# A change to a kernel

A Trainium2 kernel in raw Bass. Each change is traced through the code before it is run; then its result is given, and at the end why.

## The inputs

From the reference program:

~~~python
D_MODEL = 2048
BATCH = 1
SEQ = 512
DEPTH = 1
N_META = 16
CHUNK = 64
N_HEADS_A = 8
HEAD_DIM_K = 128
HEAD_DIM_V = 128
QK_DIM = N_HEADS_A * HEAD_DIM_K
V_DIM = N_HEADS_A * HEAD_DIM_V
CONV_K = 4
POOL_WINDOWS = (2, 4, 8, 16)
N_POOL_GROUPS = 4
POOL_GROUP_DIM = 256
POOL_DIM = N_POOL_GROUPS * POOL_GROUP_DIM
FFN_DIM = -(-(8 * D_MODEL) // (3 * 256)) * 256
RMS_EPS = 1e-6
L2_EPS = 1e-6
IN_SIZES = (QK_DIM, QK_DIM, V_DIM, V_DIM, N_HEADS_A, N_HEADS_A, POOL_DIM, D_MODEL, D_MODEL)
IN_DIM = QK_DIM * 2 + V_DIM * 2 + N_HEADS_A * 2 + POOL_DIM + D_MODEL * 2
kernel_name = 'hybrid_gated_deltanet_multiscale_pool_block'
_drawn_inputs = setup_inputs
def setup_inputs(seed: int = 0) -> dict:
    key = jax.random.key(seed)
    ks = jax.random.split(key, 20)
    f32 = jnp.float32
    nrm = lambda k, shape, scale: jax.random.normal(k, shape, f32) * scale
    gain = lambda k, shape: 1.0 + 0.02 * jax.random.normal(k, shape, f32)
    dt_init = jnp.exp(jax.random.uniform(ks[5], (DEPTH, N_HEADS_A), f32, np.log(1e-3), np.log(1e-1)))
    return {
        'x': nrm(ks[0], (BATCH, SEQ, D_MODEL), 1.0),
        'meta_tokens': nrm(ks[1], (N_META, D_MODEL), 1.0),
        'norm_mix_w': gain(ks[2], (DEPTH, D_MODEL)),
        'w_in': nrm(ks[3], (DEPTH, D_MODEL, IN_DIM), D_MODEL ** -0.5),
        'conv_w': nrm(ks[4], (DEPTH, CONV_K, 2 * QK_DIM + V_DIM), CONV_K ** -0.5),
        'a_log': jnp.log(jax.random.uniform(ks[6], (DEPTH, N_HEADS_A), f32, 1.0, 16.0)),
        'dt_bias': dt_init + jnp.log(-jnp.expm1(-dt_init)),
        'o_norm_w': gain(ks[7], (DEPTH, HEAD_DIM_V)),
        'w_proj_a': nrm(ks[8], (DEPTH, V_DIM, D_MODEL), V_DIM ** -0.5),
        'pool_w': nrm(ks[9], (DEPTH, N_POOL_GROUPS, POOL_GROUP_DIM, POOL_GROUP_DIM), POOL_GROUP_DIM ** -0.5),
        'pool_scale': gain(ks[10], (DEPTH, POOL_DIM)),
        'w_proj_b': nrm(ks[11], (DEPTH, POOL_DIM, D_MODEL), POOL_DIM ** -0.5),
        'w_out': nrm(ks[12], (DEPTH, D_MODEL, D_MODEL), D_MODEL ** -0.5),
        'norm_ffn_w': gain(ks[13], (DEPTH, D_MODEL)),
        'w_ffn_gate': nrm(ks[14], (DEPTH, D_MODEL, FFN_DIM), D_MODEL ** -0.5),
        'w_ffn_up': nrm(ks[15], (DEPTH, D_MODEL, FFN_DIM), D_MODEL ** -0.5),
        'w_ffn_down': nrm(ks[16], (DEPTH, FFN_DIM, D_MODEL), FFN_DIM ** -0.5),
        'norm_final_w': gain(ks[17], (D_MODEL,)),
    }
def setup_inputs(seed=0):
    import zlib
    import numpy as np
    out = dict(_drawn_inputs(seed))
    spreads = {}
    factors = {'norm_mix_w': 3.821,
     'o_norm_w': 27.66,
     'pool_scale': 22.708,
     'norm_ffn_w': 14.935,
     'norm_final_w': 7.997}
    for name, (base, spread) in spreads.items():
        noise = np.random.default_rng([zlib.crc32(name.encode()), seed]).standard_normal(out[name].shape)
        drawn = base * np.exp(spread * noise) if base else spread * noise
        out[name] = __import__('jax').numpy.asarray(drawn.astype(out[name].dtype))
    for name, factor in factors.items():
        out[name] = (out[name] * factor).astype(out[name].dtype)
    return out
~~~

## The kernel

This version passes the check below. Parts that the changes do not touch are left out, as marked.

~~~python
from contextlib import ExitStack
from dataclasses import dataclass
import numpy as np
import concourse.bass as bass
from concourse import mybir
from concourse.alu_op_type import AluOpType as ALU
F32 = mybir.dt.float32
F32R = mybir.dt.float32r
ACT = mybir.ActivationFunctionType
AX = mybir.AxisListType
P = 128
META = 16
# ... lines 13 to 32 left out
UNIT = 256
# ... lines 34 to 61 left out
UNITS = 2 * PAIRS
STEADY = 4
A11, A12, S2, S1, S3, S4, A22 = range(7)
OUT_KAPPA, DN_KAPPA = (4, 4), (2, 4, 4, 4, 4, 4)
OUT_UNITS, DN_UNITS = 2 * len(OUT_KAPPA), 2 * len(DN_KAPPA)
ORDER = ("b11", "b21", "t2", "t1", "t3", "b22", "t4")
LAST_ORDER = ("b11", "b21", "t1", "t2", "b22", "t3", "t4")
H_11, H_12, H_22, H_21 = range(4)
READ = dict(b11=H_11, b21=H_11, t2=H_12, t1=H_22, t3=H_22, b22=H_12, t4=H_21)
COMBO = dict(b11=A11, b21=A12, t2=S2, t1=S1, t3=S3, b22=S4, t4=A22)
# ... lines 72 to 76 left out
class Rows:
    kappa: tuple
    b_bank: tuple
    group: int
    used: int
    sums: int
# ... lines 83 to 87 left out
    def units(self):
        return 2 * len(self.kappa)
    def first_pair(self, b):
        return sum(self.kappa[:b])
    def order(self, m):
        return LAST_ORDER if m == self.units() - 1 else ORDER
    def count(self, m, what):
        return 7 * m + self.order(m).index(what) + 1
OUT = Rows(OUT_KAPPA, (2, 2), G_OUT, G_OUT, 0, 0, (0,) * 6, (16,) * (TT + 1) + (0, 0), 0, 0)
DN = Rows(DN_KAPPA, (6, 2), HL0 + 4 * UNITS, USED0 + 7 * UNITS, 4 * OUT_UNITS, 7 * OUT_UNITS,
# ... lines 98 to 101 left out
x_diag x_turned x_weighted x_hi x_lo x_lo_v h_summed hi_ready lo_ready chunk_used a_done a_copied conv_step
# ... lines 103 to 110 left out
s_sum comb_sum comb_hi comb_lo comb_stored dn_t dn_read f_summed f_mean f_rms f_scaled out_stored t_done
evicted c_done silu ay_done hq_landed hq_first
""".split()
def hybrid_block(nc, x, meta_tokens, norm_mix_w, w_in, conv_w, a_log, dt_bias, o_norm_w, w_proj_a, pool_w,
                 pool_scale, w_proj_b, w_out, norm_ffn_w, w_ffn_gate, w_ffn_up, w_ffn_down, norm_final_w, out):
    ctx = ExitStack()
    with ctx:
        S = {n: ctx.enter_context(nc.semaphore(n)) for n in SEMAPHORES}
# ... lines 119 to 128 left out
        def place(name, shape, dtype=F32, at=None):
            size = int(np.prod(shape[1:])) * 4
            offset = top[0] if at is None else at
            if at is None:
# ... lines 133 to 294 left out
        def after(engine, name, count, before=0):
            if not (isinstance(count, int) and count <= 0):
                engine.wait_ge(S[name], before + count)
        def half_of(units, group):
            return HL0 + 4 * (units - 1) + group + 1
        BUFFERS = {"out": (out_raw, out_hi, out_lo, out_t1, out_t3, out_act, h),
                   "dn": (dn_raw, dn_hi, dn_lo, t1_buf, t3_buf, act_hl, hq)}
        def rows_buffers(st):
            return BUFFERS["out" if st is OUT else "dn"]
        def rows_block(st, m, i):
            x = 4 * m + i
            return rows_buffers(st)[0][x % 6], dn_landed[x % 6], st.raw_before[x % 6] + 16 * (x // 6 + 1)
# ... lines 307 to 310 left out
        def rows_bank(st, m, what):
            if what in ("t1", "b22"):
                return 4
            return st.b_bank[min(m, 1)] if what == "b21" else (0, 6)[m % 2]
        def rows_source(st, m, what):
            raws, _, _, t1, t3, _, _ = rows_buffers(st)
            return {"b11": rows_block(st, m, 0)[0], "t2": rows_block(st, m, 1)[0], "b21": rows_block(st, m, 2)[0],
                    "b22": rows_block(st, m, 3)[0], "t1": t1, "t4": t1, "t3": t3}[what]
# ... lines 319 to 335 left out
        sums = small[:, 40:56]
# ... lines 337 to 374 left out
        def _(sp):
            def load_x(u, src, rows):
                sp.dma_start(xt[u][0:rows, :], src).then_inc(x_landed[u], 16)
            def load(g, g_static, src, k):
                if not (isinstance(g, int) and g < SLOTS):
                    sp.wait_ge(S["lo_ready"], g - (SLOTS - 1))
                s = slot(g_static)
                sp.dma_start(raw[s][:].rearrange("p (k n) -> p k n", k=k), src).then_inc(landed[s], 16)
            for name, count in FREE.items():
                sp.sem_inc(S[name], count)
# ... lines 385 to 390 left out
                at += n
            for t in range(1, TT):
                load_x(t + 1, x_v[:, t, :], P)
            for c in range(4):
                load(c, c, w_in_v[:, c:KT:4, COL_K:COL_K + UNIT], 4)
            sp.dma_start(ab_raw[:, :, :], w_in_v[:, :, COL_AB:COL_AB + 2 * HEADS]).then_inc(S["ab_landed"], 16)
            sp.dma_start(alog_b[:, :], a_log[0].partition_broadcast(P)).then_inc(S["small_landed"], 16)
            sp.dma_start(dtb_b[:, :], dt_bias[0].partition_broadcast(P)).then_inc(S["small_landed"], 16)
            for first, end, col in ((1, N_KV, COL_K), (N_KV, N_A, -N_KV * UNIT)):
                with sp.Fori(first, end) as u:
                    for c in range(4):
                        load(G_A + 4 * u + c, c, w_in_v[:, c:KT:4, bass.ds(UNIT * u + col, UNIT)], 4)
            with sp.Fori(0, N_GATES) as u:
                for c in range(4):
                    load(G_GATES + 4 * u + c, c, w_in_v[:, c:KT:4, bass.ds(COL_GATES + UNIT * u, UNIT)], 4)
            with sp.Fori(0, N_POOL) as u:
                for c in range(4):
                    load(G_P + 4 * u + c, c, w_in_v[:, c:KT:4, bass.ds(COL_P + UNIT * u, UNIT)], 4)
            sp.wait_ge(S["state_ready"], 2 * CH + 1)
            sp.dma_start(poolw[:, :, :, :], pool_w[0].rearrange("g (k p) d -> p g k d", p=P)).then_inc(S["ab_landed"], 16)
            with sp.Fori(0, N_Z) as u:
                for c in range(4):
                    load(G_Z + 4 * u + c, c, w_in_v[:, c:KT:4, bass.ds(COL_Z + UNIT * u, UNIT)], 4)
            sp.wait_ge(S["gates_stored"], FREE["gates_stored"] + 16 * N_GATES)
            def merge_unit(u, first):
                for c in range(2):
                    load(G_MERGE + 4 * u + c, c, pa_v[:, 4 * c:4 * c + 4, bass.ds(UNIT * u, UNIT)], 4)
                for c in range(2):
                    load(G_MERGE + 4 * u + 2 + c, 2 + c, pb_v[:, 4 * c:4 * c + 4, bass.ds(UNIT * u, UNIT)], 4)
                if first:
                    sp.wait_ge(S["z_y"], FREE["z_y"] + 2 * N_Z)
                else:
                    sp.wait_ge(S["merged_sum"], FREE["merged_sum"] + 2 * u)
                sp.dma_start(gate_a[:, :, :], gates_v[:, bass.ds(2 * u, 2), :]).then_inc(ffn_landed[0], 16)
                sp.dma_start(gate_b[:, :, :], gates_v[:, bass.ds(KT + 2 * u, 2), :]).then_inc(ffn_landed[1], 16)
            def rows_load(st, m, i):
                v, b = (wo_v if st is OUT else fd_v), m // 2
                k0, k = st.first_pair(b), st.kappa[b]
                buf, sem, _ = rows_block(st, m, i)
                sp.dma_start(buf[:, 0:k, :], v[:, i // 2, k0:k0 + k, dn_cols(m % 2, i % 2)]).then_inc(sem, 16)
            def act_load(st, b, what):
                c, k0, k = COMBO[what], st.first_pair(b), st.kappa[b]
                buf = rows_buffers(st)[5][c]
                src = mg_dram if st is OUT else act_dram
                for hl in range(2):
                    sp.dma_start(buf[:, hl, 0:k, :].bitcast(F32),
                                 src[hl, (MG_OF if st is OUT else DRAM_OF)[c], k0:k0 + k].rearrange("k p t -> p k t")) \
                        .then_inc(act_landed[c], 16)
            def h_load(st, np_, places):
                for c in places:
                    t0, j = ((0, 0), (0, 1), (2, 1), (2, 0))[c]
                    dst = rows_buffers(st)[6][:, c, :, np_, :]
                    src = x_v[:, t0:t0 + 2, dn_cols(np_, j)] if st is OUT else h_dram[:, c, :, np_, :]
                    sp.dma_start(dst, src).then_inc(S[HQ_LANDED[np_]], 16)
            def rows_loads(st):
                for m in range(st.units()):
                    if st is OUT and m == 0:
                        sp.wait_ge(S["lo_ready"], st.group + st.count(m, "b11"))
                        rows_load(st, 1, 2)
                        sp.wait_ge(S["comb_stored"], MG_STORED)
                        act_load(st, 0, "t4")
                        sp.wait_ge(S["dn_t"], st.sums + 4)
                        sp.wait_ge(S["lo_ready"], st.group + st.count(m, "t2"))
                        rows_load(st, 1, 3)
                        h_load(st, 1, (H_11, H_12, H_22, H_21))
                        rows_load(st, 2, 0)
                        sp.wait_ge(S["lo_ready"], st.group + st.count(m, "b22"))
                        rows_load(st, 2, 1)
                        continue
                    if m + 1 < st.units():
                        sp.wait_ge(S["lo_ready"], st.group + st.count(m, "b11"))
                        rows_load(st, m + 1, 2)
                    reload = m % 2 == 1 and m + 1 < st.units()
                    def reload_act(q):
                        if reload:
                            b = (m + 1) // 2
                            sp.wait_ge(S["chunk_used"], st.used + 7 * m + q + 1)
                            if q == 0:
                                sp.wait_ge(S["comb_stored"], st.pairs_before + 32 * (st.first_pair(b) + st.kappa[b]))
                            act_load(st, b, ORDER[q])
                    reload_act(0)
                    if m + 1 < st.units():
                        sp.wait_ge(S["dn_t"], st.sums + 4 * m + 4)
                        sp.wait_ge(S["lo_ready"], st.group + st.count(m, "t2"))
                        rows_load(st, m + 1, 3)
                    if m + 2 < st.units():
                        rows_load(st, m + 2, 0)
                    reload_act(1)
                    reload_act(2)
                    if m + 2 < st.units():
                        sp.wait_ge(S["lo_ready"], st.group + st.count(m, "b22"))
                        rows_load(st, m + 2, 1)
                    for q in range(3, 7):
                        reload_act(q)
            merge_unit(0, True)
            sp.wait_ge(S["chunk_used"], G_MERGE)
            rows_load(OUT, 0, 0)
            rows_load(OUT, 0, 1)
            sp.wait_ge(S["zb_lo"], HEADS)
            rows_load(OUT, 0, 3)
            early = OUT_KAPPA[0] + 2
            with sp.Fori(1, early) as u:
                merge_unit(u, False)
            sp.wait_ge(S["comb_stored"], 32 * OUT_KAPPA[0])
            act_load(OUT, 0, "b21")
            act_load(OUT, 0, "t2")
            with sp.Fori(early, N_MERGE) as u:
                merge_unit(u, False)
            sp.wait_ge(S["lo_ready"], G_OUT)
            act_load(OUT, 0, "b11")
            rows_load(OUT, 0, 2)
            sp.wait_ge(S["chunk_used"], G_OUT - 2)
            h_load(OUT, 0, (H_11, H_12, H_22, H_21))
            sp.wait_ge(S["chunk_used"], G_OUT)
            act_load(OUT, 0, "t1")
            rows_load(OUT, 1, 0)
            act_load(OUT, 0, "t3")
            rows_load(OUT, 1, 1)
            sp.wait_ge(S["merged_sum"], FREE["merged_sum"] + 2 * N_MERGE)
            act_load(OUT, 0, "b22")
            rows_loads(OUT)
            def ffn_load(j, g):
                v = (fg_v, fu_v)[g]
                cols = slice(UNIT * j, UNIT * (j + 1)) if isinstance(j, int) else bass.ds(UNIT * j, UNIT)
                for half in range(2):
                    rows = slice(HEADS * half, HEADS * (half + 1))
                    sp.dma_start(fraw[g][:, rows, :], v[:, rows, cols]).then_inc(ffn_landed[g], 16)
            sp.wait_ge(S["dn_t"], 4 * OUT_UNITS)
            sp.wait_ge(S["lo_ready"], G_OUT + OUT.count(OUT_UNITS - 1, "b21"))
            sp.wait_ge(S["chunk_used"], G_OUT + OUT.count(OUT_UNITS - 1, "b11"))
            ffn_load(0, 0)
            for c, what, sem in ((H_11, "b21", "gates_stored"), (H_12, "b22", "gates_stored"), (H_22, "t3", "h_stored"),
                                 (H_21, "t4", "h_stored")):
                sp.wait_ge(S["dn_read"], OUT.count(OUT_UNITS - 1, what))
                sp.dma_start(h_dram[:, c], h[:, c]).then_inc(S[sem], 16)
            sp.wait_ge(S["s_sum"], 4)
            sp.wait_ge(S["x_lo"], X0 // 2 + 4)
            ffn_load(0, 1)
            with sp.Fori(1, PAIRS) as j:
                for g in range(2):
                    sp.wait_ge(S["lo_ready"], half_of(2 * j + g - 1, 3))
                    ffn_load(j, g)
            sp.wait_ge(S["gates_stored"], STORED0 + 32)
            sp.wait_ge(S["h_stored"], 32)
            sp.wait_ge(S["lo_ready"], half_of(UNITS - 1, 3))
            rows_load(DN, 0, 0)
            rows_load(DN, 0, 1)
            sp.wait_ge(S["lo_ready"], half_of(UNITS, 3))
            rows_load(DN, 0, 2)
            rows_load(DN, 0, 3)
            sp.wait_ge(S["comb_stored"], MG_STORED + 32 * DN_KAPPA[0])
            for q, what in enumerate(ORDER):
                sp.wait_ge(S["chunk_used"], USED0 + 7 * (UNITS - 1) + min(q // 2 + 1, 4))
                act_load(DN, 0, what)
            sp.wait_ge(S["chunk_used"], USED0 + 7 * UNITS - 1)
            h_load(DN, 0, (H_22, H_21))
            h_load(DN, 1, (H_11, H_12, H_22, H_21))
            sp.wait_ge(S["chunk_used"], USED0 + 7 * UNITS)
            rows_load(DN, 1, 0)
            rows_load(DN, 1, 1)
            rows_loads(DN)
# ... lines 552 to 560 left out
        def _(pool):
# ... lines 562 to 572 left out
            def rms_of(u, rows, total, ready, count):
                pool.wait_ge(S[ready], count)
# ... lines 575 to 645 left out
                pool.tensor_copy(bcur[hf], b_all[:, row, :].rearrange("p o h -> p (o h)")).then_inc(S["staged"], 1)
            def gdn_pool(n, hf, following):
                v = 2 * n + hf
                pool.wait_ge(S["norms_summed"], 2 * v + 2)
                pool.tensor_tensor(norm_r[:, GH:], norm_e[:, GH:], minus_half[:, 0:GH], ALU.pow) \
                    .then_inc(S["norms_ready"], 1)
                pool.wait_ge(S["g_differenced"], v + 1)
                pool.tensor_tensor(B[9][:], B[9][:], over_heads(cap[:]), ALU.add).then_inc(S["g_masked"], 1)
                pool.wait_ge(S["norms_ready"], v + 1)
                pool.wait_ge(S["decay_exp"], v + 1)
                pool.tensor_tensor(B[9][:], B[9][:], heads_of(norm_r[:, GH:]), ALU.mult).then_inc(S["decay_ready"], 1)
                pool.wait_ge(S["beta_k_ready"], v + 1)
                pool.wait_ge(S["nt_ready"], v + 1)
                def level_mask(l):
                    if l == 1:
                        pool.wait_ge(S["pt_ready"], v + 1)
                    elif l >= 2:
                        pool.wait_ge(S["x_ready"], LEVELS * v + l - 1)
                    pool.tensor_tensor(mask_buf[l % 2][:], over_heads(levels[:, l, :]), heads_of(beta_k), ALU.mult) \
                        .then_inc(S["mask_ready"], 1)
                pool.tensor_tensor(B[11][:], B[10][:], over_heads(strict[:]), ALU.mult).then_inc(S["z_masked"], 1)
                level_mask(0)
                level_mask(1)
                pool.wait_ge(S["n_turned"], v + 1)
                for l in range(LEVELS):
                    pool.wait_ge(S["z_ready"], (LEVELS + 1) * v + l + 1)
                    pool.tensor_tensor(kept[:], B[11][:], over_heads(keep[:, l, :]), ALU.mult).then_inc(S["z_kept"], 1)
                    if l + 2 < LEVELS:
                        level_mask(l + 2)
                    if l == 3 and following is not None:
                        stage(*following)
                pool.wait_ge(S["o_mean"], v + 1)
                pool.tensor_tensor(orms, omean, minus_half[:, 0:GH], ALU.pow).then_inc(S["o_rms"], 1)
            stage(0, 0)
            pool.wait_ge(S["qkv_ready"], FREE["qkv_ready"] + 2 * N_A)
            with pool.Fori(0, CH - 1) as n:
                gdn_pool(n, 0, (n, 1))
                gdn_pool(n, 1, (n + 1, 0))
            gdn_pool(CH - 1, 0, (CH - 1, 1))
            gdn_pool(CH - 1, 1, None)
            pool.wait_ge(S["state_ready"], 2 * CH + 1)
            step = [0]
            def chained(ins):
                step[0] += 1
                ins.then_inc(S["window_step"], 1)
                pool.wait_ge(S["window_step"], step[0])
            for i in range(HEADS):
                pool.wait_ge(S["p_copied"], FREE["p_copied"] + i + 1)
                g = i // 2
                src = p_in[:, i, :]
                for l in range(g + 1):
                    s = 1 << l
                    dst = win[l % 2]
                    chained(pool.tensor_tensor(dst[:, 2 * s - 1:TOK], src[:, 2 * s - 1:TOK], src[:, s - 1:TOK - s],
                                               ALU.add))
                    src = dst
                mean = win[(g + 1) % 2]
                chained(pool.tensor_scalar(mean[:, META:TOK], src[:, META:TOK], 1.0 / (2 << g), None, ALU.mult))
                chained(pool.tensor_tensor(pooled[:, i, :], mean[:, META:TOK], p_in[:, i, META:TOK], ALU.subtract))
            pool.memset(minus_half[:, 8:9], -0.5).then_inc(S["pooled_ready"], 1)
            with pool.Fori(0, N_MERGE) as u:
                for m in range(2):
                    pool.wait_ge(S["yb_gated"], FREE["yb_gated"] + 2 * u + m + 1)
                    after(pool, "comb_stored", 32 * u)
                    dst = mg[:, (M_A11, M_A12)[m]:(M_A21, M_A22)[m] + 1, :]
                    pool.tensor_tensor(dst, gate_a[:, m, :].rearrange("p (i n) -> p i n", i=2),
                                       gate_b[:, m, :].rearrange("p (i n) -> p i n", i=2), ALU.add) \
                        .then_inc(S["merged_sum"], 1)
# ... lines 714 to 719 stand in the diff
                    .then_inc(S["f_rms"], 1)
        @block.scalar
        def _(act):
            def split(g, g_static, whi=whi, wlo=wlo):
                s = slot(g_static)
                if isinstance(g, int):
                    act.wait_ge(landed[s], 16 * (g // SLOTS + 1))
                    if g >= SLOTS:
                        act.wait_ge(S["chunk_used"], g - (SLOTS - 1))
                else:
                    act.wait_ge(landed[s], 4 * (g - g_static % SLOTS) + 16)
                    act.wait_ge(S["chunk_used"], g - (SLOTS - 1))
                act.activation(whi[s][:], raw[s][:], ACT.Copy).then_inc(S["hi_ready"], 1)
            def square_tile(u):
                rows = META if u == 0 else P
                act.wait_ge(x_landed[u], 16)
                if u > 0:
                    act.wait_ge(S["x_squared"], u)
                act.activation(x_junk[0:rows, :], xt[u][0:rows, :], ACT.Square, accum_out=ssq[0:rows, u:u + 1]) \
                    .then_inc(S["x_squared"], 1)
            def hi_quads(u, ybuf, cols, n):
                for q in range(4):
                    act.wait_ge(S["x_weighted"], 4 * u + q + 1)
                    act.activation(hn_hi[:, 4 * q:4 * q + 4, cols], ybuf[q][:, :, 0:n], ACT.Copy).then_inc(S["x_hi"], 1)
            for u in range(3):
                square_tile(u)
            act.wait_ge(S["rows_turned"], 1)
            act.activation(vec_a[:], PS[:, 0, 0:CONV * 3 * HEADS], ACT.Copy).then_inc(S["vectors_ready"], 1)
            act.activation(vec_b[:], PS[:, 1, 0:2 * KT + HEADS + 1], ACT.Copy).then_inc(S["vectors_ready"], 1)
            for u in range(TT + 1):
                if 3 <= u + 2 <= TT:
                    square_tile(u + 2)
                hi_quads(u, xy, x_tokens(u), META if u == 0 else P)
                if u >= 2:
                    split(u - 2, u - 2)
            split(SLOTS - 1, SLOTS - 1)
            act.wait_ge(S["ab_landed"], 16)
            act.activation(ab_h, ab_raw[:], ACT.Copy).then_inc(S["ab_hi"], 1)
            def a_unit(u, q, beside=lambda c: None):
                for c in range(4):
                    beside(c)
                    if c == 3:
                        for m in range(2):
                            act.wait_ge(*unit_tile(m, "a_done", u, G_A + 4 * u + 3))
                            act.wait_ge(S["conv_done"], FREE["conv_done"] + 2 * u + m - 1)
                            act.activation(conv_in[m][:, CONV - 1:CONV - 1 + TOK].rearrange("p (a b) -> p a b", a=2),
                                           PS[:, 2 * m:2 * m + 2, 0:HALF], ACT.Copy).then_inc(S["a_copied"], 1)
                    split(G_A + 4 * u + c + 4, c)
                for m in range(2):
                    act.wait_ge(S["conv_done"], FREE["conv_done"] + 2 * u + m + 1)
                    act.activation(tile_of(qkv, first_tile(u, q) + m), conv_acc[m][:], ACT.Silu).then_inc(S["qkv_ready"], 1)
            a_unit(0, False)
            act.wait_ge(S["logits_copied"], 1)
            act.activation(b_all[:], lg[:, :, 0:HEADS], ACT.Sigmoid).then_inc(S["ab_act"], 1)
            act.wait_ge(S["small_landed"], 32)
            act.activation(alog_b[:], alog_b[:], ACT.Exp).then_inc(S["ab_act"], 1)
            act.wait_ge(S["ab_vec"], 2)
            act.activation(ab_t[1][:], ab_t[1][:], ACT.Exp).then_inc(S["ab_act"], 1)
            act.wait_ge(S["ab_act"], 3)
            act.activation(ab_t[2][:], ab_t[1][:], ACT.Ln, bias=1.0).then_inc(S["ab_act"], 1)
            with act.Fori(1, N_KV) as u:
                a_unit(u, False)
            with act.Fori(N_KV, N_A - N_BESIDE) as u:
                a_unit(u, True)
            def meta_act():
                act.wait_ge(S["meta_pe"], 1)
                act.activation(m_square, PS[:, 7, 0:P], ACT.Square).then_inc(S["meta_act"], 1)
                act.wait_ge(S["meta_vec"], 8)
# ... lines 788 to 799 left out
            def gdn_act(n, hf):
# ... lines 801 to 808 left out
                act.activation(egc, sums[:, h0:h0 + GH], ACT.Exp).then_inc(S["decays_small"], 1)
                act.activation(egl, sums[:, 8 + h0:8 + h0 + GH], ACT.Exp).then_inc(S["decays_small"], 1)
# ... lines 811 to 887 left out
            def rows_split(st, m, what):
                x, k = st.count(m, what) - 1, st.kappa[m // 2]
                if what in ("b11", "b21", "b22"):
                    _, sem, count = rows_block(st, m, ("b11", "", "b21", "b22").index(what))
                    act.wait_ge(sem, count)
                else:
                    act.wait_ge(S["dn_t"], st.sums + 4 * m + ("t1", "t3", "t2", "t4").index(what) + 1)
                if x >= 3:
                    act.wait_ge(S["chunk_used"], st.used + x - 2)
                elif st is OUT:
# ... lines 898 to 900 left out
                act.activation(rows_buffers(st)[1][x % 3][:, 0:k, :], rows_source(st, m, what)[:, 0:k, :], ACT.Copy) \
                    .then_inc(S["hi_ready"], 1)
            def merge_act(u, splits=True):
                for c in range(4):
                    if c == 3:
                        if not splits:
                            rows_split(OUT, 0, "b11")
                            rows_split(OUT, 0, "b21")
                            rows_split(OUT, 0, "t2")
# ... lines 910 to 924 left out
            def square_h(t, part):
                before, count = ((7 * (OUT_UNITS - 1), 0) if part == 0 else
                                 (0, OUT.count(OUT_UNITS - 1, ("b22", "t4")[t // 2])))
                act.wait_ge(S["dn_read"], before + count)
# ... lines 929 to 933 left out
            for m in range(OUT_UNITS):
                for q, what in enumerate(OUT.order(m)):
# ... lines 936 to 1031 left out
            def s_high(c, source, count):
                act.wait_ge(S["s_sum"], count)
# ... lines 1034 to 1056 left out
            for q, what in enumerate(ORDER):
                rows_split(DN, 0, what)
# ... lines 1059 to 1066 left out
            for m in range(1, DN_UNITS):
                for what in DN.order(m):
                    rows_split(DN, m, what)
            n = 0
            for m in (DN_UNITS - 2, DN_UNITS - 1):
                for t0, place_, read in ((0, H_11, 2), (0, H_12, 5), (2, H_22, 6), (2, H_21, 7)):
                    act.wait_ge(S["dn_read"], DN.read + 7 * m + (7 if m == DN_UNITS - 2 else read))
# ... lines 1074 to 1081 left out
        def _(dve):
            def split(g, g_static, whi=whi, wlo=wlo):
                s = slot(g_static)
                dve.wait_ge(S["hi_ready"], g + 1)
                dve.tensor_tensor(wlo[s][:], raw[s][:], whi[s][:].bitcast(F32), ALU.subtract).then_inc(S["lo_ready"], 1)
# ... lines 1087 to 1164 left out
            def meta_dve():
                count = [0]
                def meta(ins):
                    count[0] += 1
                    ins.then_inc(S["meta_vec"], 1)
                    dve.wait_ge(S["meta_vec"], count[0])
# ... lines 1171 to 1214 left out
            def gdn_dve(n, hf):
# ... lines 1216 to 1230 left out
                dve.tensor_copy(sums, PS[:, 4, 0:16]).then_inc(S["sums_copied"], 1)
                dve.wait_ge(S["sums_copied"], v + 1)
                dve.tensor_tensor(B[9][:], bank(3), heads_of(sums[:, h0:h0 + GH]), ALU.subtract) \
                    .then_inc(S["g_differenced"], 1)
                dve.tensor_tensor(gld, sums[:, 8 + h0:8 + h0 + GH], sums[:, h0:h0 + GH], ALU.subtract) \
# ... lines 1236 to 1337 left out
                    dve.wait_ge(S["zb_done"], i // 2 * 2 + 2)
                    dve.tensor_tensor(zb_lo[:, i, :], zb_y[i % 2], zb_hi[:, i, :].bitcast(F32), ALU.subtract) \
                        .then_inc(S["zb_lo"], 1)
            with dve.Fori(0, N_Z - 1) as u:
                z_unit(u, lambda c: None)
            z_unit(N_Z - 1, zb_tiles)
            def rows_sum(st, m, what):
                k, (t1, t3) = st.kappa[m // 2], (b[:, 0:st.kappa[m // 2], :] for b in rows_buffers(st)[3:5])
                b11, b12, b21, b22 = (rows_block(st, m, i) for i in range(4))
                w11, w12, w21, w22 = (b[0][:, 0:k, :] for b in (b11, b12, b21, b22))
                if what == "t1":
                    if m > 0:
                        dve.wait_ge(S["lo_ready"], st.group + st.count(m - 1, "t4"))
                    elif st is DN:
                        dve.wait_ge(S["chunk_used"], USED0 + 7 * (UNITS - 1) + 3)
                    dve.wait_ge(b11[1], b11[2])
                    dve.wait_ge(b12[1], b12[2])
                    ins = dve.tensor_tensor(t1, w11, w12, ALU.add)
                elif what == "t3":
                    if m > 0:
                        dve.wait_ge(S["lo_ready"], st.group + st.count(m - 1, "t3"))
                    elif st is DN:
                        dve.wait_ge(S["chunk_used"], USED0 + 7 * (UNITS - 1) + 4)
                    dve.wait_ge(b22[1], b22[2])
                    ins = dve.tensor_tensor(t3, w12, w22, ALU.add)
                elif what == "t2":
                    dve.wait_ge(S["dn_t"], st.sums + 4 * m + 2)
                    ins = dve.tensor_tensor(w12, t1, w22, ALU.add)
                else:
                    dve.wait_ge(b21[1], b21[2])
                    dve.wait_ge(S["dn_t"], st.sums + 4 * m + 3)
                    dve.wait_ge(S["lo_ready"], st.group + st.count(m, "t1"))
                    ins = dve.tensor_tensor(t1, w12, w21, ALU.add)
                ins.then_inc(S["dn_t"], 1)
            def rows_low(st, m, what):
                x, k = st.count(m, what) - 1, st.kappa[m // 2]
                _, his, los, _, _, _, _ = rows_buffers(st)
                dve.wait_ge(S["hi_ready"], st.group + x + 1)
                dve.tensor_tensor(los[x % 3][:, 0:k, :], rows_source(st, m, what)[:, 0:k, :], his[x % 3][:, 0:k, :].bitcast(F32),
                                  ALU.subtract).then_inc(S["lo_ready"], 1)
            def rows_read(st, m, q):
                what = st.order(m)[q]
                dst = rows_buffers(st)[6][:, READ[what], :, m % 2, :]
                first = rows_bank(st, m, what)
                dve.wait_ge(S["chunk_used"], st.used + 7 * m + q + 1)
                if st is DN and m % 2 == 0:
                    dve.wait_ge(*((S["hq_first"], 32) if READ[what] in (H_11, H_12) else (S["xr_landed"], st.hq_before + 32)))
                else:
                    dve.wait_ge(S[HQ_LANDED[m % 2]], st.hq_before + 16 * 4)
                if 7 * m + q > 0:
                    dve.wait_ge(S["dn_read"], st.read + 7 * m + q)
                dve.tensor_tensor(dst, dst, PS[:, first:first + 2, :], ALU.subtract if what in ("t2", "t3") else ALU.add) \
                    .then_inc(S["dn_read"], 1)
            def rows_begin(st):
                rows_sum(st, 0, "t1")
                if st is DN:
                    rows_low(st, 0, "b11")
                    yield
                rows_sum(st, 0, "t3")
                if st is OUT:
                    rows_low(st, 0, "b11")
                rows_sum(st, 0, "t2")
                if st is DN:
                    rows_low(st, 0, "b21")
                yield
            def rows_dve(st, beside=lambda m, q: None):
                for m in range(st.units()):
# ... lines 1405 to 1420 stand in the diff
                for c in range(4):
                    if c == 1:
                        for m in range(2):
                            dve.wait_ge(ffn_landed[0], 16 * u + 16)
                            dve.wait_ge(*unit_tile(m, "ya_done", u, G_MERGE + 4 * u + 1))
                            dve.scalar_tensor_tensor(gate_a[:, m, :], gate_a[:, m, :], 1.0, PS[:, 4 + m, :],
                                                     ALU.add, ALU.mult).then_inc(S["ya_gated"], 1)
                    if c == 3:
                        if not splits:
                            next(rows_begin(OUT))
                        for m in range(2):
                            dve.wait_ge(ffn_landed[1], 16 * u + 16)
                            dve.wait_ge(*unit_tile(m, "yb_done", u, G_MERGE + 4 * u + 3))
                            dve.wait_ge(S["ya_gated"], FREE["ya_gated"] + 2 * u + m + 1)
                            dve.scalar_tensor_tensor(gate_b[:, m, :], gate_b[:, m, :], 1.0, PS[:, 6 + m, :],
                                                     ALU.add, ALU.mult).then_inc(S["yb_gated"], 1)
                        if not splits:
                            rows_low(OUT, 0, "b21")
                            rows_low(OUT, 0, "t2")
                        dve.wait_ge(S["merged_sum"], FREE["merged_sum"] + 2 * u + 2)
                        dve.tensor_tensor(mg[:, M_S1, :], mg[:, M_A21, :], mg[:, M_A22, :], ALU.subtract).then_inc(S["mg_sum"], 1)
                        dve.tensor_tensor(mg[:, M_S3, :], mg[:, M_A11, :], mg[:, M_A21, :], ALU.subtract).then_inc(S["mg_sum"], 1)
                        dve.wait_ge(S["mg_sum"], 4 * u + 1)
                        dve.tensor_tensor(mg[:, M_S2, :], mg[:, M_S1, :], mg[:, M_A11, :], ALU.subtract).then_inc(S["mg_sum"], 1)
                        dve.wait_ge(S["mg_sum"], 4 * u + 3)
                        dve.tensor_tensor(mg[:, M_S4, :], mg[:, M_S2, :], mg[:, M_A12, :], ALU.add).then_inc(S["mg_sum"], 1)
                    if splits:
                        split(G_MERGE + 4 * u + c + 4, c, whi_m, wlo_m)
                dve.wait_ge(S["merged_hi"], u + 1)
                dve.scalar_tensor_tensor(mg_lo[:], mg[:, 0:7, :], 0.5, mg_hi[:].bitcast(F32), ALU.mult, ALU.subtract) \
                    .then_inc(S["merged_lo"], 1)
            with dve.Fori(0, N_MERGE - 1) as u:
                merge_dve(u)
            merge_dve(N_MERGE - 1, False)
            def sum_of_h(t):
                dve.wait_ge(S["x_squared"], SQ_H + TT + t + 1)
                dve.tensor_reduce(rms_a[:, TT + 1 + t:TT + 2 + t], ssq[:, 5 + 2 * t:7 + 2 * t], AX.X, ALU.add) \
                    .then_inc(S["h_summed"], 1)
            def t_pair(j, g):
                n = 2 * j + g
                dve.wait_ge(ffn_landed[g], GATE0 + 32 * j + 32)
                if isinstance(n, int) and n == 0:
                    dve.wait_ge(S["lo_ready"], HL0)
                else:
                    dve.wait_ge(S["chunk_used"], USED0 + 7 * n - 2)
                w = fraw[g][:]
                b12 = w[:, 0:HEADS, P:UNIT]
                row = w.ap[1][0]
                both_b = bass.AP(w.tensor, w.offset, [list(w.ap[0]), [HEADS * row + P, 2], [row, HEADS], [1, P]])
                dve.tensor_tensor(t13[:], both_b, b12.unsqueeze(1).broadcast_to([P, 2, HEADS, P]), ALU.add) \
                    .then_inc(S["t_done"], 1)
            def t_two(j, g):
                n = 2 * j + g
                dve.wait_ge(S["t_done"], 3 * (n + 1) - 2)
                after(dve, "chunk_used", 7 * n - 4, USED0)
                dve.tensor_tensor(two(t2s, n)[:], t13[:, 0, :, :], fraw[g][:, HEADS:KT, P:UNIT], ALU.add).then_inc(S["t_done"], 1)
            def t_four(j, g):
                n = 2 * j + g
                dve.wait_ge(S["t_done"], 3 * (n + 1) - 1)
                dve.tensor_tensor(fraw[g][:, 0:HEADS, P:UNIT], two(t2s, n)[:], fraw[g][:, HEADS:KT, 0:P], ALU.add) \
                    .then_inc(S["t_done"], 1)
            def t_sums(j, g):
                t_pair(j, g)
                t_two(j, g)
                t_four(j, g)
            def low_a(j, g):
                n = 2 * j + g
                dve.wait_ge(S["hi_ready"], half_of(n + 1, 0))
                dve.tensor_tensor(lo_a[:], fraw[g][:, :, 0:P], hi_a[:].bitcast(F32), ALU.subtract).then_inc(S["lo_ready"], 1)
            def low_2(n):
                dve.wait_ge(S["hi_ready"], half_of(n + 1, 1))
                dve.wait_ge(S["t_done"], 3 * (n + 1) - 0)
                dve.tensor_tensor(two(lo_2s, n)[:], two(t2s, n)[:], two(hi_2s, n)[:].bitcast(F32), ALU.subtract).then_inc(S["lo_ready"], 1)
            def low_b(n):
                dve.wait_ge(S["hi_ready"], half_of(n + 1, 2))
                dve.tensor_tensor(lo_b[:], t13[:].rearrange("p a k n -> p (a k) n"), hi_b[:].bitcast(F32), ALU.subtract) \
                    .then_inc(S["lo_ready"], 1)
            def low_c(n, g):
                dve.wait_ge(S["hi_ready"], half_of(n + 1, 3))
                dve.tensor_tensor(lo_c[:], fraw[g][:, :, P:UNIT], hi_c[:].bitcast(F32), ALU.subtract).then_inc(S["lo_ready"], 1)
# ... lines 1501 to 1614 left out
            begin_down = rows_begin(DN)
# ... lines 1616 to 1627 left out
            rows_dve(DN, beside_down)
            for q in range(4, 7):
                rows_read(DN, DN_UNITS - 1, q)
# ... lines 1631 to 1645 left out
        def _(pe):
# ... lines 1647 to 1661 left out
            def first_unit(g, halves, outs, done, last_tiles, beside=lambda c: None, between=lambda: None):
                for i in range(2):
# ... lines 1664 to 1666 left out
                    for c in range(4):
                        if i == 0:
                            pe.wait_ge(S["lo_ready"], g + c + 1)
# ... lines 1670 to 1684 left out
            def chunk_products(g, g_static, j, n_chunks, moving, outs, done, freed):
                s = slot(g_static)
                pe.wait_ge(S["lo_ready"], g + 1)
# ... lines 1688 to 1921 left out
            def rows_products(st, beside=lambda m, q: None):
                _, his, los, _, _, acts, _ = rows_buffers(st)
                for m in range(st.units()):
                    k = st.kappa[m // 2]
                    for q, what in enumerate(st.order(m)):
                        x, c, base = 7 * m + q, COMBO[what], rows_bank(st, m, what)
                        start = BANK_FREE[what] is None
                        pe.wait_ge(S["lo_ready"], st.group + x + 1)
                        pe.wait_ge(act_landed[c], st.act_before[c] + 32 * (m // 2 + 1))
                        if not start:
                            pe.wait_ge(S["dn_read"], st.read + st.count(m, BANK_FREE[what]))
                        elif m >= 2 or m == 1 and what == "t1" or m == 1 and what == "b21" and st is OUT:
                            back, last_of = {"b11": (2, "t4"), "b21": (1, "b21"), "t1": (1, "b22")}[what]
                            pe.wait_ge(S["dn_read"], st.read + st.count(m - back, last_of))
                        elif st is OUT:
                            if m == 1:
                                pe.wait_ge(S["yb_gated"], FREE["yb_gated"] + 2 * N_MERGE)
                            elif what == "t1":
                                pe.wait_ge(S["ya_gated"], FREE["ya_gated"] + 2 * N_MERGE)
                        elif m == 1:
                            if what == "b11":
                                pe.wait_ge(S["dn_read"], st.read + st.count(0, "b21"))
                            else:
                                pe.wait_ge(S["ay_done"], 2 * PAIRS)
                        elif what == "b11":
                            pe.wait_ge(S["silu"], 2 * PAIRS)
                        elif what == "t1":
                            pe.wait_ge(S["c_done"], 3 * UNITS)
                        for t in range(2):
                            out = PS[:, base + t, :]
                            for i in range(k):
# ... lines 1953 to 1956 left out
                                ins = pe.matmul(out, a_lo, w_hi, start=False, skip_group_check=True,
                                                stop=i == k - 1 and what in ("b21", "b22", "t4"))
                        ins.then_inc(S["chunk_used"], 1)
                        beside(m, q)
            BANK_FREE = {"b11": None, "t2": "b11", "t3": "t2", "t4": "t3", "b21": None, "t1": None, "b22": "t1"}
# ... lines 1962 to 1976 left out
            def unit_pe(j, g, first=False, beside=lambda: None):
                n = 2 * j + g
                a, b, c = (PS[:, 3 * g + i, 0:UNIT] for i in range(3))
                pe.wait_ge(S["lo_ready"], half_of(n + 1, 0))
# ... lines 1981 to 1985 left out
                pe.wait_ge(S["lo_ready"], half_of(n + 1, 1))
                pe.wait_ge(S["evicted"], 3 * (n + 1) - 2)
                product(S2, two(hi_2s, n), two(lo_2s, n), 0, a, False, False, first)
                pe.wait_ge(S["lo_ready"], half_of(n + 1, 2))
# ... lines 1990 to 1993 left out
                pe.wait_ge(S["lo_ready"], half_of(n + 1, 3))
# ... lines 1995 to 2007 left out
            rows_products(DN)
# ... lines 2009 to 2022 left out
~~~

## The check

Each version is built for the chip and then run in the instruction-level simulator with its race detector on. The run must end, and the outputs must be finite and agree with the reference within bounds. A version can fail by a data race, a semaphore race, a deadlock, NaN or inf, wrong values, a read of memory that it has not written, or a refusal by the build. The simulator fills memory that was never written with NaN and refuses most reads of bytes that still belong to an earlier tile. The race detector takes semaphore waits and drains, with what follows from them, as order. Queue order serves between TensorE's matmuls and transposes, except in the row-tile case below; on another engine it does not order a compute instruction's write after an earlier compute instruction's read, whatever the distance. It also counts as data races, when nothing orders them, two engines on one PSUM bank and 32-partition quadrant, reads included; two matmuls from different row tiles of one tiling mode into one bank and quadrant; and two Pool instructions in which different Q7 cores both read or both write the same 16 partitions, the cores being counted from each operand's start partition. A wait on an engine's compute instruction covers its earlier compute instructions. Most reads of SBUF or PSUM bytes last written under another tensor's name are refused, padding included.

## Change 1, to the kernel above

~~~diff
--- before.py
+++ after.py
@@ -714,6 +714,29 @@
             for i in range(2):
                 for t in range(2 * i, 2 * i + 2):
                     rms_of(TT + 1 + t, P, rms_a[:, TT + 1 + t:TT + 2 + t], "h_summed", t + 1)
+            def rows_sum(m, what):
+                k, (t1, t3) = DN.kappa[m // 2], (b[:, 0:DN.kappa[m // 2], :] for b in rows_buffers(DN)[3:5])
+                b11, b12, b21, b22 = (rows_block(DN, m, i) for i in range(4))
+                w11, w12, w21, w22 = (b[0][:, 0:k, :] for b in (b11, b12, b21, b22))
+                order = ("t1", "t3", "t2", "t4").index(what)
+                pool.wait_ge(S["dn_t"], DN.sums + 4 * m + order)
+                if what == "t1":
+                    pool.wait_ge(S["lo_ready"], DN.group + DN.count(m - 1, "t4"))
+                    pool.wait_ge(b11[1], b11[2])
+                    pool.wait_ge(b12[1], b12[2])
+                    ins = pool.tensor_tensor(t1, w11, w12, ALU.add)
+                elif what == "t3":
+                    pool.wait_ge(b22[1], b22[2])
+                    ins = pool.tensor_tensor(t3, w12, w22, ALU.add)
+                elif what == "t2":
+                    ins = pool.tensor_tensor(w12, t1, w22, ALU.add)
+                else:
+                    pool.wait_ge(b21[1], b21[2])
+                    pool.wait_ge(S["lo_ready"], DN.group + DN.count(m, "t1"))
+                    ins = pool.tensor_tensor(t1, w12, w21, ALU.add)
+                ins.then_inc(S["dn_t"], 1)
+            for what in ("t1", "t3", "t2", "t4"):
+                rows_sum(1, what)
             for t in range(TT):
                 pool.wait_ge(S["f_mean"], t + 1)
                 pool.tensor_tensor(rms[:, 9 + t:10 + t], rms_a[:, 9 + t:10 + t], minus_half[:, 0:1], ALU.pow) \
@@ -1405,16 +1428,17 @@
                     for q, what in enumerate(st.order(m)):
                         if m == 0 and q < (3 if st is OUT else 2):
                             continue
-                        if m > 0 and q == 0:
+                        own = st is OUT or m != 1
+                        if m > 0 and q == 0 and own:
                             rows_sum(st, m, "t1")
                             rows_sum(st, m, "t3")
-                        if what == "b21":
+                        if what == "b21" and own:
                             rows_sum(st, m, "t2")
                         x = 7 * m + q
                         if x >= 3:
                             rows_read(st, (x - 3) // 7, (x - 3) % 7)
                         rows_low(st, m, what)
-                        if q == 3:
+                        if q == 3 and own:
                             rows_sum(st, m, "t4")
                         beside(m, q)
             def merge_dve(u, splits=True):
~~~

### Trace

1. The diff in order.
 - Hunk 1 (Pool): after the `rms_of` loop and before the `f_mean` loop, a Pool-side `rows_sum(m, what)` is defined and called for `m = 1` with t1, t3, t2, t4. It touches `t1_buf`, `t3_buf`, the raw blocks of DN unit 1, and semaphores `dn_t`, `lo_ready` and the landing semaphores.
 - Hunk 2 (DVE, `rows_dve`): `own = st is OUT or m != 1` skips the t1/t3, t2 and t4 sums on DVE for DN unit 1. Nothing else in the loop alters.

2. Numbers. `OUT_KAPPA` has two entries, so OUT_UNITS = 4 and DN.sums = 16. DN_UNITS = 12. For m = 1, `kappa[0]` = 2, so k = 2. `rows_block` gives x = 4m + i: unit 1 has w11 at x=4 (slot 4), w12 at x=5 (slot 5), w21 at x=6 (slot 0) and w22 at x=7 (slot 1). Unit 2 has x = 8..11 in slots 2, 3, 4, 5. Unit 3 starts at x = 12, 13 in slots 0, 1. Unit 1 uses `ORDER`: b11, b21, t2, t1, t3, b22, t4.

3. Are the Pool operands legal? All are SBUF fp32 tensors of up to 128 partitions; PSUM is not touched. The op is `tensor_tensor` with `ALU.add`, as this engine already runs elsewhere. Nothing new is allocated. Closed.

4. Do the `dn_t` counts still agree? Pool waits `DN.sums + 4*m + order`: 20, 21, 22, 23 for t1, t3, t2, t4, and raises it to 21, 22, 23, 24. ACT `rows_split` for unit 1 waits 21 for t1, 22 for t3, 23 for t2, 24 for t4. These agree. Could DVE and Pool increments mix? Pool waits for 20, which needs all four DVE sums of unit 0. DVE's next increment, t1 of unit 2, waits `lo_ready` at `count(1, "t4")` = 14; that low part waits `hi_ready`, whose ACT instruction waits `dn_t` 24. So DVE comes after all four Pool increments, and no semaphore race follows.

5. Can it deadlock? Pool t1 needs `lo_ready` at `count(0, "t4")` = 7 and blocks x=4, 5; both are loaded before `rows_loads(DN)`. Pool t3 needs x=7, which SP loads after `dn_t` 20 and `lo_ready` at `count(0, "t2")`, both from unit 0. Pool t4 needs x=6, loaded at unit 0's b11, and `lo_ready` at `count(1, "t1")` = 11. DVE reaches that low part after ACT's t1 split, which needs `dn_t` 21. No cycle appears. The following Pool waits are on `f_mean`, whose producing lines are left out; the names place it after the down projection, and no printed line makes unit 1 wait on it.

6. Are the overwritten temporaries free? The DVE form waited `count(m - 1, "t3")` before t3; Pool's t3 drops that wait. Pool's t1 waited for `lo_ready` 7, the low part of t4 in unit 0, which follows the low part of t3 on DVE (position 5 of 7). ACT's reads of t1 and t3 precede those low parts through `hi_ready`. Pool t2 writes w12 in place; t1 and t3 read w12 earlier, and t2 waits `dn_t` 22. Pool t4 reads the new w12 after waiting 23, and overwrites t1 after `lo_ready` 11, the low part of t1. All close.

7. Now the waits that the moved instructions provided for others. SP in unit m = 1 runs, in `rows_loads`:
 `sp.wait_ge(S["lo_ready"], st.group + st.count(m, "b11"))`
 `rows_load(st, m + 1, 2)`
 The count is 7 + 0 + 1 = 8. The load is unit 2, i = 2: x = 10, slot 4. Slot 4 holds w11 of unit 1, which the t1 sum reads: `ins = pool.tensor_tensor(t1, w11, w12, ALU.add)`. What orders that read before the DMA write?

8. Before the change the t1 sum was a DVE instruction issued ahead of `rows_low(st, 1, "b11")`, at q = 0. The increment to 8 comes from that `rows_low`, and a wait on an engine's compute instruction covers its earlier compute instructions, so the load followed the sum. Now the sum sits on Pool and that coverage goes. Does the b11 low part depend on Pool's t1 by another path? It waits `hi_ready` at `group + 8`. ACT's b11 split waits the landing of x=4 and `chunk_used` at `used + 7 - 2` = used + 5; it has no `dn_t` wait, since it takes the raw-block branch. PE's fifth product of unit 0 (t3) depends on unit 0's parts. DVE ahead of it runs `rows_read(DN, 0, 4)`, which waits `chunk_used` used + 5, the landed h, and `dn_read`. None names a Pool increment of unit 1.

9. Does SP itself carry a later `dn_t` from before? In unit 0 it waited `dn_t` at 16 + 0 + 4 = 20, which is reached before Pool's t1 can start. The wait for 24 (`st.sums + 4 * m + 4` with m = 1) stands after this load, ahead of `rows_load(st, 2, 3)`. `reload_act(0)` also comes after the load. So neither covers it. Pool t1 starts at `lo_ready` 7, the SP load at `lo_ready` 8; both follow the same stretch and no edge joins them. The Trainium skill's page on DMA orders a DMA only by completion semaphores and by what its issuing queue waited on, so nothing else orders it. DVE's `beside_down` lines are left out and no printed line shows a wait there.

10. The remaining reused slots. Slot 5 (w12, x=11), slot 0 (w21, x=12) and slot 1 (w22, x=13) are loaded after SP's `dn_t` 24 wait, so they follow all Pool sums. Loads x=8, 9 go to slots 2, 3, which unit 1 does not use. Only slot 4 is exposed. In unit 2 and later DVE owns the sums again and the old coverage returns.

11. Weighing: counts, temporaries and progress hold. The one fault is Pool's read of w11 in slot 4 against SP's DMA of x = 10 into the same slot: a write after read with no order on any schedule, which a race detector based on waits reports whatever the timing. The wrong-value outcome would need an actual late read, so the race ranks first. The forecast is a data race on `dn_raw` slot 4.

Verdict before the run: it fails with a data race (chance of passing: 6 in 100).

### Result

The version failed with a data race.

~~~text
RaceCondition: Single-core race (core 0)
WRITE(dn_raw4_247) without proper synchronization with prior op READ(dn_raw4_247) which is Pool instruction #348, but this WRITE is only synchronized with Pool instructions through #347. The current op is SDMA packets on HWDGE queue of SP (qSPDynamicHW) engines 0,1,2,3,4,5,6,7,8,9,10,11,12,13,14,15 (#380 on engine 0).
Prior Instruction I-1634 :  PL TensorTensor wait:S[dn_landed5]>=48 out=[dt.float32@t1_buf_242_set:[[2048, 128], [1, 1024]]] in=[dt.float32@dn_raw4_247_set:[[2048, 128], [1, 1024]], dt.float32@dn_raw5_248_set:[[2048, 128], [1, 1024]]] op=AluOpType.add  update:S[dn_t]++1
Current Instruction I-793 :  SP DMACopy wait:S[lo_ready]>=388 out=[dt.float32@dn_raw4_247_set:[[2048, 128], [512, 4], [1, 512]]] in=[dt.float32@in_w_ffn_down_set+1310720:[[2048, 128], [524288, 4], [1, 512]]] queue=qSPDynamicHW mode=Copy oob_is_err=True cce_op=AluOpType.bypass single_packet=False ant_dge_precooked=True  update:S[dn_landed4]+=16
~~~

## Trying a fix

Steps 7 to 9 found it: Pool instruction #348 is unit 1's t1 sum reading `dn_raw4`; the SP DMA behind `lo_ready` 388 is `rows_load(st, 2, 2)`, x = 10. SP needs `dn_t` 21 before that load; step 10 clears the other slots.

~~~diff
--- before.py
+++ after.py
@@ -460,4 +460,6 @@
                     if m + 1 < st.units():
                         sp.wait_ge(S["lo_ready"], st.group + st.count(m, "b11"))
+                        if st is DN and m == 1:
+                            sp.wait_ge(S["dn_t"], st.sums + 4 * m + 1)
                         rows_load(st, m + 1, 2)
                     reload = m % 2 == 1 and m + 1 < st.units()
~~~

`dn_t` reaches 21 only when Pool's t1 sum has completed, so its read of slot 4 precedes the DMA. That sum needs unit 0's low parts and blocks x = 4 and 5, all issued before this wait, so no cycle appears. Later increments 22 to 24 follow the counted one on Pool, which keeps the semaphore ordered. The remaining risk is a second fault in left-out lines such as `beside_down`. Chance of passing: 91 in 100.

The patched version passed the check.

The pass confirms that the added wait orders the reload of slot 4 after Pool's t1 sum, with no deadlock or second fault in the simulator; the patched version was not run on a chip. It cures the fault and leaves all four sums on Pool. It gives up the overlap of this load, and of the SP work queued behind it, with that sum. No other printed reload needs mending.

## Why change 1 failed

The deciding rule is the check's: a wait on an engine's compute instruction covers that engine's earlier compute instructions, and another engine's instruction only where further semaphore waits lead back to it. Before the change the t1 sum stood ahead of `rows_low(st, 1, "b11")` on DVE, so SP's wait for that low part covered the sum's read of w11.

A chip is exposed too: the Trainium skill's overview page calls unsynchronised concurrent access a real hazard. A late Pool read would take unit 2's weights (not run).

The trace in hindsight. Steps 7, 8 and 9 decided it, and they hold: the load at group + 8, the loss of the DVE coverage and SP's lack of a later `dn_t` wait. Step 9 left the `beside_down` lines open; the result settles that they add no ordering for this pair. Step 5's progress past `f_mean` rested on left-out lines; the pass of the patched version supports it. The trace named no second fault, and step 10's exposure of slot 4 alone fits the one added wait.

To carry over. When an instruction that reads a buffer moves to another engine, find every wait that covered it only through a later increment of the old engine, above all the DMA that reloads the buffer.
